# A change to a kernel

A Trainium2 kernel in raw Bass. Each change is traced through the code before it is run; then its result is given, and at the end why.

## The inputs

From the reference program:

~~~python
D_MODEL = 1024
BATCH = 1
SEQ = 1024
DEPTH = 1
DEC_BATCH = 8
DEC_SEQ = 16
PAST_LEN = 256
CHUNK = 64
MIX_W = D_MODEL // 2
HEAD_DIM = 64
LRU_BLOCKS = MIX_W // HEAD_DIM
LRU_BD = MIX_W // LRU_BLOCKS
LRU_CONV = 4
LRU_C = 8.0
SWA_HEADS = MIX_W // HEAD_DIM
SWA_KV = max(1, SWA_HEADS // 4)
WINDOW = 128
WINDOW_CHUNKS = WINDOW // CHUNK
RWKV_HEADS = MIX_W // HEAD_DIM
RWKV_HD = HEAD_DIM
W_LORA = 64
A_LORA = 64
G_LORA = 128
RWKV_COLS = 3 * MIX_W + W_LORA + A_LORA + G_LORA
RWKV_SPLITS = [MIX_W, 2 * MIX_W, 3 * MIX_W, 3 * MIX_W + W_LORA, 3 * MIX_W + W_LORA + A_LORA]
N_BRANCH = 3
SWA_COLS = (SWA_HEADS + 2 * SWA_KV) * HEAD_DIM
IN_COLS = 2 * MIX_W + SWA_COLS + RWKV_COLS + N_BRANCH * D_MODEL
IN_SPLITS = [MIX_W, 2 * MIX_W, 2 * MIX_W + SWA_COLS, 2 * MIX_W + SWA_COLS + RWKV_COLS]
N_MEM = 256
X_HEADS = 4
X_HD = D_MODEL // X_HEADS
D_FF = 11 * D_MODEL // 4
FFN_CONV = 3
RMS_EPS = 1e-6
GN_EPS = 64e-5
NEG = -1e30
~~~

The reference program's inputs, by name, type and shape:

~~~text
x_prompt: float32 [1, 1024, 1024]
x_sample: float32 [8, 16, 1024]
mem_prompt: float32 [1, 256, 1024]
state_lru_conv: float32 [1, 8, 3, 512]
state_lru_h: float32 [1, 8, 512]
cache_swa_k: float32 [1, 8, 128, 2, 64]
cache_swa_v: float32 [1, 8, 128, 2, 64]
state_rwkv_shift: float32 [1, 8, 1, 1792]
state_rwkv: float32 [1, 8, 8, 64, 64]
cache_mem_k: float32 [1, 8, 256, 4, 256]
cache_mem_v: float32 [1, 8, 256, 4, 256]
state_ffn_conv: float32 [1, 8, 2, 5632]
norm_mix: float32 [1, 1024]
w_in: float32 [1, 1024, 6656]
b_gate: float32 [1, 3, 1024]
lru_conv_w: float32 [1, 4, 512]
lru_conv_b: float32 [1, 512]
lru_gate_w: float32 [1, 2, 8, 64, 64]
lru_gate_b: float32 [1, 2, 512]
lru_lambda: float32 [1, 512]
swa_sink: float32 [1, 8]
rwkv_mu: float32 [1, 1792]
rwkv_w0: float32 [1, 512]
rwkv_w2: float32 [1, 64, 512]
rwkv_a0: float32 [1, 512]
rwkv_a2: float32 [1, 64, 512]
rwkv_g2: float32 [1, 128, 512]
rwkv_k_k: float32 [1, 512]
rwkv_k_a: float32 [1, 512]
rwkv_r_k: float32 [1, 8, 64]
rwkv_ln_w: float32 [1, 512]
rwkv_ln_b: float32 [1, 512]
w_branch: float32 [1, 3, 512, 1024]
w_out: float32 [1, 1024, 1024]
norm_x: float32 [1, 1024]
norm_mem: float32 [1, 1024]
w_xq: float32 [1, 1024, 1024]
w_mem_kv: float32 [1, 1024, 2048]
w_xo: float32 [1, 1024, 1024]
norm_ffn: float32 [1, 1024]
w_up: float32 [1, 1024, 5632]
ffn_conv_w: float32 [1, 3, 5632]
w_down: float32 [1, 2816, 1024]
norm_final: float32 [1024]
~~~

## The kernel

This version passes the check below. Parts that the changes do not touch are left out, as marked.

~~~python
from contextlib import ExitStack
import numpy as np
import concourse.bass as bass
from concourse import mybir
F32 = mybir.dt.float32
F32R = mybir.dt.float32r
ALU = mybir.AluOpType
ACT = mybir.ActivationFunctionType
AX = mybir.AxisListType
P = 128
D = 1024
KD = D // P
SEQ = 1024
NB, NS = 8, 16
T = SEQ + NB * NS
TC = 384
NTC = T // TC
TT = T // P
MIX = 512
KM = MIX // P
NH, HD = 8, 64
CH = 64
NCH = SEQ // CH
FF = 2816
KF = FF // P
# ... lines 26 to 29 left out
DEC = float(np.exp(-0.5))
# ... lines 31 to 36 stand in the diff
       ("norm_mem", 8), ("norm_ffn", 8), ("ffn_conv_w", 132), ("norm_final", 8)]
# ... lines 38 to 44 left out
def shape_masks():
# ... lines 46 to 60 left out
    col = np.arange(KM * P)[None, :] + np.zeros((P, 1), int)
# ... lines 62 to 69 left out
MROWS = MRESET + TC + P
# ... lines 71 to 82 stand in the diff
    def sb(self, name, shape, dt=F32):
        return self.ctx.enter_context(self.nc.sbuf_tensor(f"{self.name}_{name}", shape, dt))
    def banks(self, n=8):
        return [self.ctx.enter_context(self.nc.psum_tensor(f"{self.name}_bank{i}", [P, 512], F32)) for i in range(n)]
    def sem(self, name):
        if name not in self.sems:
            self.sems[name] = self.nc.alloc_semaphore(f"{self.name}_{name}")
        return self.sems[name]
class Units:
    def __init__(self, st, tag, tiles):
        self.tiles = tiles
        self.raw = [st.sb(f"{tag}_raw{s}", [P, KD, P]) for s in range(2)]
        self.lo, self.hi = ([st.sb(f"{tag}_{n}{s}", [P, KD, P], F32R) for s in range(2)] for n in ("lo", "hi"))
        self.arrived = [st.sem(f"{tag}_w_arrived{s}") for s in range(2)]
        self.rounded, self.rest = st.sem(f"{tag}_w_rounded"), st.sem(f"{tag}_w_rest")
        self.ready, self.used = st.sem(f"{tag}_unit_ready"), st.sem(f"{tag}_unit_used")
        units = sorted((slots[0], slots[1], j, col, n) for j, (_, _, parts) in enumerate(tiles) for col, n, slots in parts)
        self.units = [(j, col, n) for _, _, j, col, n in units]
        self.half_at = {s: (u, i) for u, unit in enumerate(units) for i, s in enumerate(unit[0:2])}
        self.first = [parts[0][2][0] for _, _, parts in tiles]
        self.last = [parts[-1][2][1] for _, _, parts in tiles]
        self.closed_by = [max(u for u, unit in enumerate(self.units) if unit[0] == j) + 1 for j in range(len(tiles))]
        self.hi_at = {min(self.last[j - 2] + 2, self.first[j] - 2): j for j in range(2, len(tiles))}
        self.lo_at = {s + 1: j for s, j in self.hi_at.items()}
        self.load_at = {s: j + 2 for s, j in self.lo_at.items() if j + 2 < len(tiles)}
# ... lines 108 to 110 left out
    def load(self, eng, j):
        if j >= 2:
            eng.wait_ge(self.rest, j - 1)
        eng.dma_start(self.raw[j % 2][:], self.tiles[j][0]).then_inc(self.arrived[j % 2], 16)
    def split_hi(self, act, j):
        act.wait_ge(self.arrived[j % 2], 16 * (j // 2 + 1))
        if j >= 2:
            act.wait_ge(self.ready, self.closed_by[j - 2])
        act.copy(self.hi[j % 2][:], self.raw[j % 2][:]).then_inc(self.rounded, 1)
    def split_lo(self, dve, j):
        dve.wait_ge(self.rounded, j + 1)
        dve.tensor_tensor(self.lo[j % 2][:], self.raw[j % 2][:], self.hi[j % 2][:].bitcast(F32), ALU.subtract).then_inc(self.rest, 1)
    def bank(self, u, banks):
        return banks[u % len(banks)][:, 0:self.units[u][2]]
    def half(self, pe, slot, operands, banks, x_ready=None):
        if slot not in self.half_at:
            return
        u, second = self.half_at[slot]
        j, col, n = self.units[u]
        xh, xl = operands[self.tiles[j][1]]
# ... lines 131 to 152 left out
    def __init__(self, st, env, io, banks, turned, weighted):
        self.st, self.io, self.banks, self.ident = st, io, banks, env["mask"]("ident")
        self.turned, self.weighted = turned, weighted
        ring = lambda count, name, shape: [st.sb(f"{name}{i}", shape) for i in range(count)]
        self.q, self.k, self.v = ring(self.RING, "q", [P, 4, CH]), ring(self.RING, "k", [P, 2, P]), ring(self.RING, "v", [P, P])
        self.x, self.stat, self.vt = ring(3, "scores", [P, 4, P]), ring(3, "stat", [P, 6, 4]), ring(3, "v_t", [P, P])
        self.pt, self.ob = st.sb("probs_t", [P, 4, P]), ring(2, "attended", [P, 4, CH])
        self.sink, self.sinkq, self.nsink = st.sb("sink", [P, NH]), st.sb("sink_of_row", [P, 4]), st.sb("sink_negated", [P, 4])
# ... lines 161 to 164 left out
        _, nk = self.keys(c)
# ... lines 166 to 170 left out
    def load(self, sp, c):
        S, zt, s = self.st.sem, self.io["z"], c % self.RING
        lo, nk = self.keys(c)
        if c >= self.RING:
            sp.wait_ge(S("scores"), c - self.RING + 1)
        keys = slice(lo, lo + nk)
        arrived = S(f"chunk_in{s}")
        sp.dma_start(self.q[s][:], zt[Z_Q:Z_K, :, c * CH:(c + 1) * CH].rearrange("n p t -> p n t")).then_inc(arrived, 16)
        sp.dma_start(self.k[s][:, 0, 0:nk], zt[Z_K, :, keys]).then_inc(arrived, 16)
        for b in range(2):
            sp.dma_start(self.k[s][64 * b:64 * b + 64, 1, 0:nk], zt[Z_K, 64 - 64 * b:128 - 64 * b, keys]).then_inc(arrived, 16)
        sp.dma_start(self.v[s][:, 0:nk], zt[Z_V, :, keys]).then_inc(arrived, 16)
    def score(self, pe, c):
        S, s = self.st.sem, c % self.RING
# ... lines 185 to 188 left out
        _, nk = self.keys(c)
# ... lines 190 to 194 left out
        S = self.st.sem
        _, nk = self.keys(c)
# ... lines 197 to 203 left out
        S = self.st.sem
        _, nk = self.keys(c)
# ... lines 206 to 214 left out
        S, x, z = self.st.sem, self.x[c % 3], self.stat[c % 3]
        _, nk = self.keys(c)
# ... lines 217 to 225 left out
        S = self.st.sem
# ... lines 227 to 231 left out
        S = self.st.sem
        _, nk = self.keys(c)
# ... lines 234 to 238 left out
        S = self.st.sem
# ... lines 240 to 242 left out
        S = self.st.sem
# ... lines 244 to 251 left out
        S, z = self.st.sem, self.stat[c % 3]
# ... lines 253 to 265 left out
        S, x, z = self.st.sem, self.x[c % 3], self.stat[c % 3]
        _, nk = self.keys(c)
# ... lines 268 to 276 left out
        S = self.st.sem
# ... lines 278 to 284 left out
        banks, GB = [bank(f"dense{i}") for i in range(4)], [bank(f"gate{i}") for i in range(2)]
        SUMS = GB[0]
        S, sb = st.sem, st.sb
        dense, xh, xl, rs = env["dense"], env["xh"], env["xl"], env["rs"]
        vec, masks = env["vec"], env["masks"]
        V = lambda n, k: vec[:, VAT[n] + k:VAT[n] + k + 1]
        cols = lambda c: slice(c * TC, (c + 1) * TC)
# ... lines 292 to 316 left out
        at = lambda times, slot: [f for f in sorted(times) if times[f] == slot]
# ... lines 318 to 678 left out
        S = st.sem
        sb = st.sb
        two = lambda name, shape: [sb(f"{name}{i}", shape) for i in range(2)]
        vec, ident, head = env["vec"], env["mask"]("ident"), env["mask"]("head")
        V = lambda n, k: vec[:, VAT[n] + k:VAT[n] + k + 1]
        wide = lambda n, k: V(n, k).broadcast_to([P, TC])
        dense, rs = env["dense"], env["rs"]
        START, END = env["slots"]["prepare"]
        z_tiles = {j: Z_Q + i for i, j in enumerate(j for j in range(len(dense.tiles)) if START <= dense.first[j] < END and dense.tiles[j][1] == "x")}
        units = {s + 1: u for s, (u, second) in dense.half_at.items() if second and START <= s < END}
        ring_of = {u: i for i, u in enumerate(sorted(units.values()))}
# ... lines 690 to 711 left out
        at = lambda times, h: [x for x in sorted(times) if times[x] == h]
# ... lines 713 to 783 left out
                    pool.tensor_copy(env["decay_end"][:, f, c * TC // CH:(c * TC + n) // CH], d[:, CH - 1:n:CH]).then_inc(S("decay_end"), 1)
                    if n < TC:
                        pool.tensor_copy(env["decay_end"][:, f, NCH:], d[:, n + NS - 1::NS]).then_inc(S("decay_end_sample"), 1)
# ... lines 787 to 1024 left out
    def __init__(self, st, env, io, banks):
        self.st, self.io, self.banks, self.ident = st, io, banks, env["mask"]("ident")
        sb, NK = st.sb, self.NK
        self.q, self.k, self.v = sb("q_all", [P, 4, NB * NS]), sb("k_new", [P, 2, T - SEQ + P]), sb("v_new", [P, T - SEQ + P])
        self.qs = sb("q_by_sample", [P, NB, 4, NS])
        self.sink, self.ob = sb("sink_of_line", [P, 1]), sb("attended_sample", [P, 4, NB * NS])
        self.kc, self.vc = sb("k_sample", [P, 2, NB, NK]), sb("v_sample", [NK, NB, P])
        self.x, self.stat, self.pt = sb("scores_sample", [P, NB, NK + 1]), sb("stat_sample", [P, 3, NB]), sb("probs_t_sample", [NK, NB, P])
# ... lines 1033 to 1035 left out
    def sem(self, name):
        return self.st.sem("sample_" + name)
    def load(self, eng):
        S, io, zt = self.sem, self.io, self.io["z"]
        eng.dma_start(self.q[:], zt[Z_Q:Z_K, :, SEQ:T].rearrange("n p t -> p n t")).then_inc(S("qkv_in"), 16)
        eng.dma_start(self.k[:, 0], zt[Z_K, :, SEQ - P:T]).then_inc(S("qkv_in"), 16)
        for b in range(2):
            eng.dma_start(self.k[64 * b:64 * b + 64, 1], zt[Z_K, 64 - 64 * b:128 - 64 * b, SEQ - P:T]).then_inc(S("qkv_in"), 16)
        eng.dma_start(self.v[:], zt[Z_V, :, SEQ - P:T]).then_inc(S("qkv_in"), 16)
        eng.dma_start(self.sink[:], io["sink_lines"]).then_inc(S("qkv_in"), 16)
        eng.dma_start(self.kc[:, :, :, NS:self.NK], io["swa_k"]).then_inc(S("cache_in"), 16)
        eng.dma_start(self.vc[NS:self.NK], io["swa_v"]).then_inc(S("cache_in"), 16)
    def store_caches(self, eng):
        S, io = self.sem, self.io
# ... lines 1050 to 1054 left out
        S = self.sem
# ... lines 1056 to 1058 left out
        S, q, k = self.sem, self.q, self.k
# ... lines 1060 to 1065 left out
        S = self.sem
# ... lines 1067 to 1071 left out
        S = self.sem
# ... lines 1073 to 1076 left out
        S, NK = self.sem, self.NK
# ... lines 1078 to 1093 left out
        S, NK, x, z = self.sem, self.NK, self.x, self.stat
# ... lines 1095 to 1105 left out
        S = self.sem
# ... lines 1107 to 1109 left out
        S, NK, x, z = self.sem, self.NK, self.x, self.stat
# ... lines 1111 to 1117 left out
        S, NK = self.sem, self.NK
# ... lines 1119 to 1123 left out
        S, NK = self.sem, self.NK
# ... lines 1125 to 1127 left out
        S = self.sem
# ... lines 1129 to 1135 left out
        S = self.sem
# ... lines 1137 to 1140 left out
def stage_windows(nc, env, io):
    with Stage(nc, "windows") as st:
# ... lines 1143 to 1145 left out
        S, sb = st.sem, st.sb
        dense, ms = env["dense"], env["mem_rs"]
# ... lines 1148 to 1152 left out
        units = {s + 1: u for s, (u, second) in dense.half_at.items() if second and START <= s < END}
# ... lines 1154 to 1158 left out
        at = lambda times, h: [x for x in sorted(times) if times[x] == h]
        with nc.Block() as block:
# ... lines 1161 to 1189 left out
                sp.wait_ge(sample.sem("stored"), 16 * 4)
# ... lines 1191 to 1236 left out
            def _(pe):
                operands = {"mem": (env["mem_hi"], env["mem_lo"])}
                for h in SLOTS:
# ... lines 1240 to 1252 left out
                        sample.turn(pe, h - TURN)
# ... lines 1254 to 1260 stand in the diff
        OUT, NRM = bank("attended"), bank("norm")
# ... lines 1262 to 1265 left out
        dense, rs = env["dense"], env["rs"]
        START, END = env["slots"]["delta"]
# ... lines 1268 to 1274 stand in the diff
        KBt = two("K_B_tok", [P, 2, W4])
# ... lines 1276 to 1287 left out
        OT = two("o", t4)
        X, U = st.sb("X", [P, W4]), st.sb("U", [P, W4])
        dev2 = dev = st.sb("dev", t4)
        Sx, Stmp = st.sb("state", half), st.sb("state_sum", half)
        S0c = keys[:].rearrange("p q w n t -> p (q w n t)").rearrange("p (n b v) -> p n b v", n=KM, b=NB)
        LAST = TT - 1
        X0T, O0 = (AR[(LAST + 1) % 3][:, :, w, :] for w in range(2))
        S = st.sem
        mask, vec = env["mask"], env["vec"]
# ... lines 1297 to 1316 left out
        with nc.Block() as block:
            @block.sync
            def _(eng):
# ... lines 1320 to 1333 left out
                def load_bonus(n):
                    if n:
                        eng.wait_ge(S("branch_out"), n)
                    for w in range(2):
# ... lines 1338 to 1344 stand in the diff
                    if h - 2 in emptied_at:
                        store_gates(emptied_at[h - 2])
                def store_gates(u):
# ... lines 1348 to 1359 stand in the diff
                        load_bonus(n)
                    for q in range(9):
                        fill(r, q, dense_at)
                    if 1 <= r + 1 < TT:
                        load_tokens(r + 1)
                    if r + 2 < TT:
                        load_tile(r + 2)
# ... lines 1367 to 1386 stand in the diff
            @block.scalar
            def _(act):
# ... lines 1389 to 1393 left out
                def sigmoid(u):
                    act.wait_ge(dense.used, u + 1)
# ... lines 1396 to 1404 left out
                def copy_l(t):
# ... lines 1406 to 1408 left out
                    for s in range(2):
                        act.copy(LL[:, s].rearrange("p w n t -> p (w n t)"), INV[:, s, :]).then_inc(S("L"), 1)
                def deviation2(n):
                    act.wait_ge(S("centred"), n + 1)
                    act.activation(dev2[:], OT[n % 2][:], ACT.Square).then_inc(S("dev2"), 1)
                def deviation(n):
                    act.wait_ge(S("var"), n + 1)
                    act.activation(flat(dev[:]), NRM[:], ACT.Sqrt, scale=1.0 / HD, bias=env["eps"][:, 1:2]).then_inc(S("dev"), 1)
# ... lines 1417 to 1423 stand in the diff
                    for ct in range(KM):
                        o = OT[n % 2][:, ct]
                        act.activation(o, o, ACT.Identity, scale=vb1("rwkv_ln_w", ct), bias=vb1("rwkv_ln_b", ct)).then_inc(S("affine"), 1)
                for r in ROUNDS:
# ... lines 1428 to 1474 left out
                    for q in (12, 13, 14):
# ... lines 1476 to 1481 stand in the diff
# ... lines 1482 to 1486 left out
                def dense_at(h):
                    if h in emptied_at:
                        empty(emptied_at[h])
                    if h in dense.lo_at:
                        dense.split_lo(dve, dense.lo_at[h])
                def empty(u):
                    _, col, n = dense.units[u]
# ... lines 1494 to 1500 stand in the diff
                    tt(by_head(X[rows(c), :]), XU[rows(c), :, 0:KM * HD].rearrange("p s (n v) -> p s n v", n=KM),
                       by_head(Z1[b % 2][rows(c), :]), ALU.add).then_inc(S("X_added"), 1)
                def new_state(b, c):
                    n = 2 * b + c
                    dve.wait_ge(S("S_update"), n + 1)
# ... lines 1506 to 1508 left out
                    tt(Sx[:], Stmp[:], env["decay_end"][:, :, n:n + 1].broadcast_to(half), ALU.mult).then_inc(S("state"), 1)
# ... lines 1510 to 1537 left out
                def mask_rows(part, src):
                    if part:
                        dve.wait_ge(S("S_update"), NCH + 1)
                    else:
                        dve.wait_ge(S("U_copied"), NCH + 1)
                    for s in range(NB):
                        dve.tensor_scalar(Um[:, s, :], src[:], env["sample_rows"][:, s:s + 1], None, ALU.mult).then_inc(S("row_masked"), 1)
# ... lines 1545 to 1551 stand in the diff
                def sample_state():
                    dve.wait_ge(S("S_update"), NCH + 2)
                    for ct, src in enumerate((INV[:, 0], INV[:, 1], NRM[:], XU[:, 1])):
                        bk = src.rearrange("p (b v) -> p b v", b=NB)
                        link(tt(S0c[:, ct], S0c[:, ct], bk, ALU.add))
                        tt(S0c[:, ct], S0c[:, ct], env["decay_end"][:, ct, NCH:].rearrange("p (b o) -> p b o", o=1).broadcast_to([P, NB, HD]),
                           ALU.mult).then_inc(S("state_sample"), 1)
                for r in ROUNDS:
# ... lines 1560 to 1637 left out
                        merge(t, 4)
# ... lines 1639 to 1644 stand in the diff
                operands = {"x": (env["xh"], env["xl"])}
# ... lines 1646 to 1648 left out
                col = lambda p, n=HD: slice(p * n, (p + 1) * n)
# ... lines 1650 to 1854 left out
    def __init__(self, st, tag, tiles, uses, raw, split):
        self.tiles, self.raw, self.hi, self.lo = tiles, raw[0], split[0], split[1]
        self.raw_of, self.split_of = raw[1], split[2]
        self.upto = [sum(uses[:j + 1]) for j in range(len(uses))]
        self.before_raw, self.before_split, self.turn = [], [], []
        for j in range(len(tiles)):
            same = [i for i in range(j) if self.raw_of(i) == self.raw_of(j)]
            self.before_raw.append(same[-1] if same else None)
            self.turn.append(len(same) + 1)
            same = [i for i in range(j) if self.split_of(i) == self.split_of(j)]
            self.before_split.append(same[-1] if same else None)
        self.arrived = [st.sem(f"{tag}_w_arrived{s}") for s in range(len(self.raw))]
        self.rounded, self.rest, self.done = st.sem(f"{tag}_w_rounded"), st.sem(f"{tag}_w_rest"), st.sem(f"{tag}_unit_done")
    def load(self, eng, j):
        if j >= len(self.tiles):
            return
        (src, kt), r = self.tiles[j], self.raw_of(j)
        if self.before_raw[j] is not None:
            eng.wait_ge(self.rest, self.before_raw[j] + 1)
        eng.dma_start(self.raw[r][:, 0:kt], src).then_inc(self.arrived[r], 16)
    def split_hi(self, act, j):
        if j >= len(self.tiles):
            return
        kt, r, s = self.tiles[j][1], self.raw_of(j), self.split_of(j)
        act.wait_ge(self.arrived[r], 16 * self.turn[j])
        if self.before_split[j] is not None:
            act.wait_ge(self.done, self.upto[self.before_split[j]])
        act.copy(self.hi[s][:, 0:kt], self.raw[r][:, 0:kt]).then_inc(self.rounded, 1)
    def split_lo(self, dve, j):
        if j >= len(self.tiles):
            return
        kt, r, s = self.tiles[j][1], self.raw_of(j), self.split_of(j)
        dve.wait_ge(self.rounded, j + 1)
        dve.tensor_tensor(self.lo[s][:, 0:kt], self.raw[r][:, 0:kt], self.hi[s][:, 0:kt].bitcast(F32), ALU.subtract).then_inc(self.rest, 1)
    def multiply(self, pe, j, bank, operand, k0, start, stop, before=None):
# ... lines 1890 to 1904 left out
R1_AT, R2_AT, PIECES_AT, W_AT, RS_AT, KEPT_AT, SMALL_AT, LATE_KIB = 0, 72, 144, 169.5, 193.5, 198, 202, 206.5
R2_CHUNK = 24
W_MORE_AT = R2_AT + 2 * R2_CHUNK + 12
class Late(Stage):
    def __init__(self, nc, name, base):
        super().__init__(nc, name)
        self.base = base
    def at(self, kib, name, shape, dt=F32):
        return self.nc.alloc_sbuf_tensor_at(f"{self.name}_{name}", shape, dt, offset=self.base + int(kib * 1024))
def late_weights(late):
    part = lambda n, kib, dt: late.at(kib, f"w_{n}", [P, KD, P], dt)
    raw = [part("raw0", W_AT, F32), part("raw1", W_AT + 4, F32), part("raw2", W_MORE_AT, F32)]
    hi = [part("hi0", W_AT + 8, F32R), part("hi1", W_AT + 16, F32R), part("hi2", W_MORE_AT + 4, F32R)]
    lo = [part("lo0", W_AT + 12, F32R), part("lo1", W_AT + 20, F32R), part("lo2", W_MORE_AT + 8, F32R)]
# ... lines 1919 to 1925 stand in the diff
    order = [(kind, f) for f in range(KD) for kind in (0, 1)] + [(2, f) for f in range(KD)] + [("out", f) for f in range(KD)]
    Q_ORDER = (2, 0, 1)
    units = [(kind, f, c) for kind, f in order for c in range(NTC)] + [("q", f, c) for c in Q_ORDER for f in range(KD)]
    tile_of = [n // NTC for n in range(len(order) * NTC)] + [len(order) + i for i in range(NTC * KD)]
    at = {key: n for n, key in enumerate(units)}
# ... lines 1931 to 1933 left out
    LAST = qu(KD)
    weight = lambda kind, f: (io["w_out"][f], KD) if kind == "out" else (io["w_branch"][kind * KD + f], KM)
    tiles = [weight(kind, f) for kind, f in order] + [(io["w_xq"][f], KD) for c in Q_ORDER for f in range(KD)]
    ring = lambda j: j % 2 if j < qt(KD) else (0, 1, 2)[(j - qt(KD)) % 3]
    raws, hi, lo = env["late_weights"]
    W = Weights(st, "w", tiles, [NTC] * len(order) + [1] * (NTC * KD), (raws, ring), (hi, lo, ring))
# ... lines 1940 to 1943 left out
    INS, OUTS_, RAWS = 5, 3, 6
    pieces = st.at(PIECES_AT, "pieces", [P, INS + OUTS_ + 3 + RAWS, TC])
    ins, outs = (lambda i: pieces[:, i % INS]), (lambda o: pieces[:, INS + o % OUTS_])
    tmp, raw = (lambda i: pieces[:, INS + OUTS_ + i % 3]), (lambda r: pieces[:, INS + OUTS_ + 3 + r % RAWS])
    roots = st.at(RS_AT, "rs", [P, NTC, TC])
    sq, sumsq, rs = tmp, (lambda c: raw(c)), (lambda c: roots[:, c])
    masks = env["late_masks"]
    ident, ones = masks[:, 0:P], masks[:, P:2 * P]
# ... lines 1952 to 1979 left out
    dense = lambda n: banks[bank_no[n]][:, 0:TC]
# ... lines 1981 to 1994 left out
    operand_of = {0: lambda k, c: (R1[:, k, cols(c)], R1[:, KM + k, cols(c)]), 1: lambda k, c: (R1[:, 2 * KM + k, cols(c)], R1[:, 3 * KM + k, cols(c)]),
                  2: lambda k, c: (R2[:, c, k], R2[:, c, KM + k]), "out": lambda k, c: (R1[:, k, cols(c)], R1[:, KD + k, cols(c)]),
                  "q": lambda k, c: (R2[:, c, k], R2[:, c, KD + k])}
    branch_no = lambda br, c, k: br * NTC * KM + c * KM + k
    branch = [(br, c, k) for br in range(3) for c in range(NTC) for k in range(KM)]
    SPLIT_AT = {-1: branch[0:4], 0: branch[4:8], 1: branch[8:12], 2: branch[12:16], 3: branch[16:20], 4: branch[20:24]}
# ... lines 2001 to 2005 left out
    def emptied(eng, n):
        kind, f, c = units[n]
        if kind == "q":
# ... lines 2009 to 2020 stand in the diff
                sp.wait_ge(S("taken"), i - INS + 1)
            if what == "partial":
                n = out_no(1, f, c)
                sp.wait_ge(S(f"stored{n % OUTS_}"), 16 * (n // OUTS_ + 1))
            src = {"gate": lambda: io["gates"][f, :, cols(c)], "partial": lambda: io["partial"][:, f, cols(c)],
# ... lines 2026 to 2035 left out
        def load_group(g):
# ... lines 2037 to 2043 left out
            for j in range(NB // 2):
# ... lines 2045 to 2047 left out
# ... lines 2048 to 2059 stand in the diff
            if n >= 2 and units[n - 2][0] in (1, "out"):
# ... lines 2061 to 2065 left out
            if opens(n):
                if n == LAST:
                    sp.wait_ge(W.done, through(KD - 1))
# ... lines 2069 to 2075 stand in the diff
                sp.dma_start(kv[:, KD:], io["kv"][:, KD:]).then_inc(S("values_in"), 16)
        for i in range(KD + 3, 2 * KD + 5):
            W.load(sp, qt(i))
# ... lines 2079 to 2102 left out
    def gpsimd(pool):
        pool.wait_ge(S("branch_rest"), len(branch))
        for n in range(at["out", 0, 0], Q0):
# ... lines 2106 to 2110 left out
            else:
                pool.wait_ge(S("added"), i - 2)
                pool.tensor_tensor(sumsq(c), sumsq(c), sq(i), ALU.add).then_inc(S("added"), 1)
# ... lines 2114 to 2118 left out
# ... lines 2119 to 2128 stand in the diff
                act.wait_ge(W.done, at[2, 0, 0])
            act.copy(R1[:, f, cols(c)], tmp(c)).then_inc(S("merged_rounded"), 1)
        def output_row(f, c):
# ... lines 2132 to 2136 left out
            act.activation(R2[:, c, f], outs(n), ACT.Copy, scale=V("norm_x", f)).then_inc(S("x_rounded"), 1)
            if i >= 3:
                act.wait_ge(S("added"), i - 2)
# ... lines 2140 to 2146 stand in the diff
            act.copy(v[:, m, f:f + 512], banks[5 + n % 2][:]).then_inc(S("v_copied"), 1)
        def exponentials(u):
            act.wait_ge(S("centred"), u + 1)
            act.activation(s_[u % 3][:], s_[u % 3][:], ACT.Exp, scale=SC).then_inc(S("exp"), 1)
        def copy_probs(u):
            act.wait_ge(S("probs_turned"), u + 1)
            for n in range(2):
                act.copy(pt[:, 2 * n:2 * n + 2].rearrange("p h m t -> p (h m t)"), banks[2 + n][:]).then_inc(S("probs_t"), 1)
# ... lines 2155 to 2184 left out
        def copy_samples():
            i = len(out_no_of)
            r = i % 2
            act.wait_ge(S(f"out_stored{r}"), 16 * (i // 2))
            for n in range(2):
                act.wait_ge(S("samples_turned"), n + 1)
                act.copy(o[r][:, 4 * n:4 * n + 4], dt_(n)).then_inc(S("out_copied"), 1)
            act.wait_ge(S("out_copied"), 2 * i + 2)
            act.dma_start(io["xo"][:, :, SEQ:T], o[r][:]).then_inc(S(f"out_stored{r}"), 16)
# ... lines 2194 to 2207 stand in the diff
            elif kind == "out":
                output_row(f, c)
            if n - 1 in SUMS_AT:
                root(SUMS_AT[n - 1])
# ... lines 2212 to 2264 left out
    def vector(dve, ffn_step):
        tt, stt = dve.tensor_tensor, dve.scalar_tensor_tensor
        steps = [0]
        def link(ins):
            steps[0] += 1
# ... lines 2270 to 2280 stand in the diff
            if n >= OUTS_:
                dve.wait_ge(S(f"stored{n % OUTS_}"), 16 * (n // OUTS_))
        def inverse(c):
            i = SUMMED.index(c)
            dve.wait_ge(S("root"), i + 1)
            dve.reciprocal(rs(c), rs(c)).then_inc(S("inverse"), 1)
# ... lines 2287 to 2362 left out
        def first_rest(u):
            t = UNIT_TILE[u]
            if t == 0:
                dve.wait_ge(S("added"), KD * NTC)
                dve.wait_ge(S("summed"), NTC)
            for n in range(2):
# ... lines 2369 to 2377 stand in the diff
                    operand_lo(n - 2)
                    inverse(2)
                    empty(n - 1)
                else:
                    empty(n - 1)
# ... lines 2383 to 2389 stand in the diff
                inverse(SUMS_AT[n - 2])
        W.split_lo(dve, qt(10))
        empty_q(8)
        W.split_lo(dve, qt(11))
# ... lines 2394 to 2444 left out
    def tensor(pe, ffn_step):
        def sums(c):
            i = SUMMED.index(c)
            pe.wait_ge(S("masks_in"), 16)
# ... lines 2449 to 2455 stand in the diff
                emptied(pe, before_in_bank[n])
            before = None
            if f == 0:
                name, count = {0: ("branch_rest", lambda k: branch_no(0, c, k)), 1: ("branch_rest", lambda k: branch_no(1, c, k)),
                               2: ("branch_rest", lambda k: branch_no(2, c, k)), "out": ("merged_rest", lambda k: row(k, c)),
                               "q": ("x_rest", lambda k: row(k, c))}[kind]
                before = lambda k: pe.wait_ge(S(name), count(k) + 1)
# ... lines 2463 to 2616 left out
        weigh(8)
# ... lines 2618 to 2624 stand in the diff
    def unit(key, ws):
        units.append(key)
        tiles_of.append(range(len(tiles), len(tiles) + len(ws)))
        tiles.extend(ws)
    for c in range(NTC):
        for f in range(KD):
            unit(("xo", c, f, 0), [(io["w_xo"][f], KD)])
        for p in range(KF):
            for s in range(2):
                unit(("up", c, p, s), [(io["w_up"][p + s * KF], KD)])
        for f in range(KD):
            unit(("down", c, f, 0), [(io["w_down"][f][:, k0:k0 + n, :], n) for k0, n in PARTS])
    return units, tiles_of, tiles
def ffn_programs(st, mix, banks, env, io):
    SUMS = banks[7]
    S, vec = st.sem, env["vec"]
    V = lambda n, k: vec[:, VAT[n] + k:VAT[n] + k + 1]
    units, tiles_of = env["ffn_units"]
    N = len(units)
    at = {key: n for n, key in enumerate(units)}
    done_at = lambda n: tiles_of[n][-1] + 1
    W, E = env["ffn_weights"], env["ffn_operands"]
    h_at = lambda part, k: 1.5 * k if part == "hi" else 33 + 1.5 * k if k < 12 else 84 + 1.5 * (k - 12)
    H = [[st.at(h_at(part, k), f"h_{part}{k}", [P, TC], F32R) for k in range(KF)] for part in ("hi", "lo")]
    XT = st.at(52, "xt", [P, KD, TC])
    RAW = 4
    raw = st.at(102, "raw", [P, RAW, TC])
    spare = raw[:].rearrange("p n t -> p (n t)")
    state = spare[:, 0:2 * KF * NB * 2].rearrange("p (f b k) -> p f b k", f=2 * KF, k=2)
# ... lines 2654 to 2663 left out
    sq, sumsq, rs = rows("square", SMALL_AT + 1.5, SMALL_AT + 3), rows("sum", PIECES_AT + 24, 130), rows("rs", 99, 100.5)
    ones = env["late_masks"][:, P:2 * P]
    padded = lambda x: x[:, 2 + BODY:PAD].rearrange("p (b s) -> p b s", b=NB)
    by_sample = lambda x: x.rearrange("p (b s) -> p b s", b=NB)
    cols = lambda c: slice(c * TC, (c + 1) * TC)
# ... lines 2669 to 2671 left out
    dense = lambda n: banks[bank_no[n]][:, 0:TC]
# ... lines 2673 to 2965 left out
    def tensor(pe):
# ... lines 2967 to 3003 left out
# ... lines 3004 to 3013 stand in the diff
            def _(sp):
                load_row, step, finish = ffn["sync"](sp)
                mix["sync"](sp, load_row, step)
# ... lines 3017 to 3051 left out
def input_tiles(st, in_tiles, start, io):
# ... lines 3053 to 3064 left out
    for i in range(2 * KD):
        if i < early:
            part = (begin + 36 + 2 * i, begin + 37 + 2 * i)
        elif i < early + held:
            part = (after + 2 * (i - early), after + 2 * (i - early) + 1)
        else:
            part = (after + CARRY + 4 * (i - early - held), after + CARRY + 4 * (i - early - held) + 2)
# ... lines 3072 to 3074 left out
    for i, f in enumerate(range(Z_G, Z_N)):
        tiles.append((io["w_in"][f], "x", three(begin + 6 * i)))
    slots["delta"] = (begin, begin + 6 * (Z_N - Z_G))
    return Units(st, "win", tiles), slots
def hybrid_stream_step(nc, io):
# ... lines 3080 to 3104 stand in the diff
               "sample_rows": masks[:, MROWS:MHEADS],
               "heads_of": lambda f: masks[:, MHEADS + f * NH:MHEADS + (f + 1) * NH],
               "heads_to": lambda f: masks[0:NH, MHEADS + KM * NH + f * P:MHEADS + KM * NH + (f + 1) * P]}
        pairs = [(kind, f) for g in range(KM) for kind, f in (("rw", 2 * g), ("rw", 2 * g + 1), ("lx", g), ("ly", g))]
        env["in_tiles"] = pairs + [("rw", f) for f in range(2 * KM, NRW)]
        start = {"rw": Z_RW, "lx": Z_LX, "ly": Z_LY}
# ... lines 3111 to 3117 stand in the diff
                env["mem_hi"], env["mem_lo"] = (hold(f"mem_{n}", [P, KD, NMEM], F32R) for n in ("hi", "lo"))
                env["mem_rs"] = hold("mem_rs", [P, NMEM], F32)
                env["carried"] = [early.enter_context(nc.psum_tensor(f"carried{i}", [P, 512], F32)) for i in range(2)]
# ... lines 3121 to 3124 left out
def lay_out(i):
    c = np.ascontiguousarray
    feat = lambda x: c(x.T.reshape(-1, P, x.shape[0]).transpose(1, 0, 2))
    tiles = lambda w: c(w.reshape(w.shape[0] // P, P, w.shape[1] // P, P).transpose(2, 1, 0, 3))
# ... lines 3129 to 3189 left out
~~~

## The check

Each version is built for the chip and then run in the instruction-level simulator with its race detector on. The run must end, and the outputs must be finite and agree with the reference within bounds. A version can fail by a data race, a semaphore race, a deadlock, NaN or inf, wrong values, a read of memory that it has not written, or a refusal by the build. The simulator fills memory that was never written with NaN and refuses most reads of bytes that still belong to an earlier tile.

## Change 1, to the kernel above

~~~diff
--- before.py
+++ after.py
@@ -31,6 +31,7 @@
 Z_LX, Z_LY, Z_Q, Z_K, Z_V, Z_RW, Z_G, Z_N = 0, 4, 8, 12, 13, 14, 28, 52
 NRW = Z_G - Z_RW
 CARRY = 4
+GATES = 3
 VEC = [("norm_mix", 8), ("b_gate", 24), ("lru_conv_w", 16), ("lru_conv_b", 4), ("lru_gate_b", 8),
        ("lru_lambda", 4), ("rwkv_mu", 14), ("rwkv_w0", 4), ("rwkv_a0", 4), ("rwkv_k_k", 4),
        ("rwkv_k_a", 4), ("rwkv_r_k", 4), ("rwkv_ln_w", 4), ("rwkv_ln_b", 4), ("norm_x", 8),
@@ -71,12 +72,15 @@
 MHEADS = MROWS + NB
 MW = MHEADS + KM * (NH + P)
 class Stage:
-    def __init__(self, nc, name):
-        self.nc, self.name, self.ctx, self.sems = nc, name, ExitStack(), {}
+    def __init__(self, nc, name, within=None):
+        self.nc, self.name, self.ctx, self.sems, self.within = nc, name, ExitStack(), {}, within
     def __enter__(self):
         self.ctx.__enter__()
         return self
     def __exit__(self, *e):
+        if self.within:
+            self.within.sems |= {f"{self.name}_{n}": sem for n, sem in self.sems.items()}
+            return self.ctx.__exit__(*e)
         self.nc.clear_and_free_semaphores(list(self.sems.values()))
         self.nc.all_engine_barrier()
         return self.ctx.__exit__(*e)
@@ -1254,7 +1258,8 @@
                     if h in (WEIGH, WEIGH + 1):
                         sample.weigh(pe, h - WEIGH)
 def stage_delta(nc, env, io):
-    with Stage(nc, "delta") as st:
+    late, first = env["late"], env["late_first"]
+    with Stage(nc, "delta", env["shared"]) as st:
         two_banks = lambda name: st.ctx.enter_context(nc.psum_tensor(f"{st.name}_{name}", [P, 2, 512], F32))
         bank = lambda name: st.ctx.enter_context(nc.psum_tensor(f"{st.name}_{name}", [P, 512], F32))
         INV, XU = two_banks("inverse"), two_banks("solve")
@@ -1268,7 +1273,6 @@
         gate_tile = {j: i for i, j in enumerate(j for j in range(len(dense.tiles)) if START <= dense.first[j])}
         emptied_at = {s + 1: u for s, (u, second) in dense.half_at.items() if second and START <= s < END}
         ring_of = {u: i for i, u in enumerate(sorted(emptied_at.values()))}
-        GATES = 3
         gates = [st.sb(f"gates{i}", [P, TC]) for i in range(GATES)]
         AR = [st.sb(f"AR_{i}", [P, KM, 2, P]) for i in range(3)]
         Vt = [st.sb(f"V_tok_{i}", [P, W4]) for i in range(3)]
@@ -1338,7 +1342,7 @@
                         eng.dma_start(BG[:, w], io["features"][4 + w, :, :, n * P:(n + 1) * P]).then_inc(S("bonus_in"), 16)
                 def store_branch(n):
                     eng.wait_ge(S("branch_out"), n + 1)
-                    eng.dma_start(io["branch"][2, :, :, n * P:(n + 1) * P], OT[n % 2][:]).then_inc(S(f"out_stored{n % 2}"), 16)
+                    eng.dma_start(io["branch"][2, :, :, n * P:(n + 1) * P], OT[n % 2][:]).then_inc(late.sem(f"delta_out_stored{n % 2}"), 16)
                 def dense_at(h):
                     if h in dense.load_at:
                         dense.load(eng, dense.load_at[h])
@@ -1348,12 +1352,15 @@
                     j, col, n = dense.units[u]
                     i = ring_of[u]
                     eng.wait_ge(S("gates"), i + 1)
-                    eng.dma_start(io["gates"][gate_tile[j], :, col:col + n], gates[i % GATES][:]).then_inc(S(f"gates_stored{i % GATES}"), 16)
+                    eng.dma_start(io["gates"][gate_tile[j], :, col:col + n], gates[i % GATES][:]).then_inc(late.sem(f"delta_gates_stored{i % GATES}"), 16)
                 load_tile(0)
                 load_tokens(0)
                 load_tile(1)
                 for r in ROUNDS:
                     n = r - 2
+                    if n == LAST:
+                        eng.wait_ge(S("S_update"), NCH + 2)
+                        first["sync"](eng)
                     if is_tile(n - 1):
                         store_branch(n - 1)
                     if is_tile(n):
@@ -1367,20 +1374,16 @@
                     if r == LAST:
                         eng.wait_ge(S("KG"), TT)
                         eng.dma_start(S0c, io["s0"]).then_inc(S("state0_in"), 16)
+                    if r == LAST + 2:
+                        store_branch(LAST)
+                        eng.wait_ge(S("state"), NCH)
+                        eng.dma_start(io["o_state_p"], Sx[:]).then_inc(late.sem("delta_states_stored"), 16)
+                        eng.wait_ge(S("state_sample"), KM)
+                        eng.dma_start(io["o_state_s"], S0c).then_inc(late.sem("delta_states_stored"), 16)
                     for q in range(9, 15):
                         fill(r, q, dense_at)
                 for h in range(END, END + 3):
                     dense_at(h)
-                store_branch(LAST)
-                eng.wait_ge(S("state"), NCH)
-                eng.dma_start(io["o_state_p"], Sx[:]).then_inc(S("stored"), 16)
-                eng.wait_ge(S("state_sample"), KM)
-                eng.dma_start(io["o_state_s"], S0c).then_inc(S("stored"), 16)
-                eng.wait_ge(S("stored"), 16 * 2)
-                for slot in range(GATES):
-                    eng.wait_ge(S(f"gates_stored{slot}"), 16 * (len(ring_of) // GATES))
-                for slot in range(2):
-                    eng.wait_ge(S(f"out_stored{slot}"), 16 * ((TT + 1 - slot) // 2))
             @block.gpsimd
             def _(pool):
                 pool.memset(Sx[:], 0.0).then_inc(S("state_zero"), 1)
@@ -1417,7 +1420,7 @@
                 def attended(b):
                     act.wait_ge(S("O_part"), 2 * b + 2)
                     if b >= 2:
-                        act.wait_ge(S(f"out_stored{b % 2}"), 16 * (b // 2))
+                        act.wait_ge(late.sem(f"delta_out_stored{b % 2}"), 16 * (b // 2))
                     act.copy(flat(OT[b % 2][:]), OUT[:]).then_inc(S("o"), 1)
                 def affine(n):
                     act.wait_ge(S("normed"), n + 1)
@@ -1476,6 +1479,8 @@
                         fill(r, q, dense_at)
                 for h in range(END, END + 2):
                     dense_at(h)
+                act.wait_ge(dense.used, len(dense.units))
+                first["scalar"](act)
             @block.vector
             def _(dve):
                 steps = [0]
@@ -1494,7 +1499,7 @@
                     i = ring_of[u]
                     dve.wait_ge(dense.ready, u + 1)
                     if i >= GATES:
-                        dve.wait_ge(S(f"gates_stored{i % GATES}"), 16 * (i // GATES))
+                        dve.wait_ge(late.sem(f"delta_gates_stored{i % GATES}"), 16 * (i // GATES))
                     tt(gates[i % GATES][:], dense.bank(u, dense_banks), rs[:, col:col + n], ALU.mult).then_inc(dense.used, 1)
                 def add_x(b, c):
                     dve.wait_ge(S("X"), 2 * b + c + 1)
@@ -1545,7 +1550,7 @@
                 def sample_attended(b):
                     dve.wait_ge(S("O_part"), NCH + 1)
                     dve.wait_ge(S("X0T_copied"), 4)
-                    dve.wait_ge(S(f"out_stored{b % 2}"), 16 * (b // 2))
+                    dve.wait_ge(late.sem(f"delta_out_stored{b % 2}"), 16 * (b // 2))
                     for c, src in enumerate((OUT[:], XU[:, 0, :])):
                         part = src.rearrange("p (n t) -> p n t", n=KM)[:, :, chunk(c)]
                         tt(OT[b % 2][:, :, chunk(c)], part, O0[:, :, chunk(c)], ALU.add).then_inc(S("o_sample"), 1)
@@ -1639,6 +1644,7 @@
                     for q in (13, 14):
                         fill(r, q, dense_at)
                 dense_at(END)
+                first["vector"](dve)
             @block.tensor
             def _(pe):
                 mm_ = lambda *a, **k: pe.matmul(*a, skip_group_check=True, **k)
@@ -1919,7 +1925,6 @@
     return raw, hi, lo
 def mix_programs(st, banks, env, io):
     NBK = 7
-    SUMS = banks[NBK]
     S, vec = st.sem, env["vec"]
     V = lambda n, k: vec[:, VAT[n] + k:VAT[n] + k + 1]
     cols = lambda c: slice(c * TC, (c + 1) * TC)
@@ -2009,12 +2014,34 @@
             eng.wait_ge(S("q"), n - Q0 + 1)
         else:
             eng.wait_ge(S("taken"), piece_of[units[n]] + 1)
+    def load_branch(sp, br, c, k):
+        r = branch_no(br, c, k)
+        if r >= RAWS:
+            sp.wait_ge(S("branch_rest"), r - RAWS + 1)
+        sp.dma_start(raw(r), io["branch"][br, :, k, cols(c)]).then_inc(S(f"branch_in{r % RAWS}"), 16)
+    def branch_hi(act, br, c, k):
+        r = branch_no(br, c, k)
+        act.wait_ge(S(f"branch_in{r % RAWS}"), 16 * (r // RAWS + 1))
+        act.copy(operand_of[br](k, c)[0], raw(r)).then_inc(S("branch_rounded"), 1)
+    def branch_lo(dve, br, c, k):
+        r = branch_no(br, c, k)
+        dve.wait_ge(S("branch_rounded"), r + 1)
+        hi, lo = operand_of[br](k, c)
+        dve.tensor_tensor(lo, raw(r), hi.bitcast(F32), ALU.subtract).then_inc(S("branch_rest"), 1)
+    def first_sync(sp):
+        W.load(sp, 0)
+        for b in branch[0:6]:
+            load_branch(sp, *b)
+        W.load(sp, 1)
+    def first_scalar(act):
+        W.split_hi(act, 0)
+        for b in SPLIT_AT[-1]:
+            branch_hi(act, *b)
+    def first_vector(dve):
+        W.split_lo(dve, 0)
+        for b in SPLIT_AT[-1]:
+            branch_lo(dve, *b)
     def sync(sp, load_row, ffn_step):
-        def load_branch(br, c, k):
-            r = branch_no(br, c, k)
-            if r >= RAWS:
-                sp.wait_ge(S("branch_rest"), r - RAWS + 1)
-            sp.dma_start(raw(r), io["branch"][br, :, k, cols(c)]).then_inc(S(f"branch_in{r % RAWS}"), 16)
         def load_piece(i):
             what, f, c = incoming[i]
             if i >= INS:
@@ -2048,12 +2075,10 @@
                 else:
                     src, dst = io["mem_v"][b][:, :, half * D // 2:(half + 1) * D // 2], slot[:].rearrange("p (m f) -> p m f", m=2)
                 sp.dma_start(dst, src).then_inc(S(f"group_in{r}"), 16)
-        W.load(sp, 0)
-        for b in branch[0:6]:
-            load_branch(*b)
-        W.load(sp, 1)
         for b in branch[6:12]:
-            load_branch(*b)
+            load_branch(sp, *b)
+        for name, count in env["delta_stores"]:
+            sp.wait_ge(S(name), count)
         sp.dma_start(masks[:], io["masks"][:, 0:2 * P]).then_inc(S("masks_in"), 16)
         loaded = 0
         for n in range(LAST + 1):
@@ -2069,7 +2094,7 @@
                 W.load(sp, tile_of[n] + 2)
             for b in branch[12 + 4 * n:16 + 4 * n] if n < 3 else branch[20 + n:21 + n]:
                 if n < 3 or n >= 4:
-                    load_branch(*b)
+                    load_branch(sp, *b)
             if n == qu(1):
                 sp.wait_ge(W.done, OUT_DONE)
                 sp.dma_start(kv[:, 0:KD], io["kv"][:, 0:KD]).then_inc(S("keys_in"), 16)
@@ -2119,10 +2144,6 @@
         for a in range(2):
             pool.tensor_copy(qm[:, :, a::2, a * NS:(a + 1) * NS], per_sample[:, :, a::2]).then_inc(S("q_masked"), 1)
     def scalar(act, ffn_step):
-        def branch_hi(br, c, k):
-            r = branch_no(br, c, k)
-            act.wait_ge(S(f"branch_in{r % RAWS}"), 16 * (r // RAWS + 1))
-            act.copy(operand_of[br](k, c)[0], raw(r)).then_inc(S("branch_rounded"), 1)
         def merged_hi(f, c):
             act.wait_ge(S("taken"), piece_of[2, f, c] + 2)
             if f == 0 and c == 0:
@@ -2140,7 +2161,7 @@
             act.activation(sq(i), outs(n), ACT.Square).then_inc(S("squared"), 1)
         def root(c):
             act.wait_ge(S("summed"), SUMMED.index(c) + 1)
-            act.activation(rs(c), SUMS[:, 0:TC], ACT.Sqrt, scale=1.0 / D, bias=env["eps"][:, 0:1]).then_inc(S("root"), 1)
+            act.activation(rs(c), banks[NBK][:, 0:TC], ACT.Sqrt, scale=1.0 / D, bias=env["eps"][:, 0:1]).then_inc(S("root"), 1)
         def copy_values(n):
             m, f = n // 2, (n % 2) * 512
             act.wait_ge(S("v_turned"), n + 1)
@@ -2194,14 +2215,11 @@
         def split_first(j):
             act.wait_ge(W.done, through(21 + j))
             FW.split_hi(act, j)
-        W.split_hi(act, 0)
-        for b in SPLIT_AT[-1]:
-            branch_hi(*b)
         for n in range(LAST + 1):
             if opens(n):
                 W.split_hi(act, tile_of[n] + 1)
             for b in SPLIT_AT.get(n, []):
-                branch_hi(*b)
+                branch_hi(act, *b)
             kind, f, c = units[n - 1] if n else (None, 0, 0)
             if kind == 2:
                 merged_hi(f, c)
@@ -2270,11 +2288,6 @@
             ins.then_inc(S("dve_step"), 1)
             dve.wait_ge(S("dve_step"), steps[0])
         up = lambda x: x.rearrange("p (h o) -> p h o", o=1).broadcast_to([P, XH, NMEM])
-        def branch_lo(br, c, k):
-            r = branch_no(br, c, k)
-            dve.wait_ge(S("branch_rounded"), r + 1)
-            hi, lo = operand_of[br](k, c)
-            tt(lo, raw(r), hi.bitcast(F32), ALU.subtract).then_inc(S("branch_rest"), 1)
         def taken(i):
             dve.wait_ge(S(f"piece_in{i % INS}"), 16 * (i // INS + 1))
         def free_out(n):
@@ -2369,9 +2382,8 @@
                 dve.wait_ge(S("first_rounded"), 2 * t + n + 1)
                 hi, lo = (e[:, 4 * n:4 * n + 4, t * P:(t + 1) * P] for e in E[0])
                 tt(lo, dt_(n), hi.bitcast(F32), ALU.subtract).then_inc(S("first_rest"), 1)
-        W.split_lo(dve, 0)
-        for b in SPLIT_AT[-1]:
-            branch_lo(*b)
+        for slot in range(2):
+            dve.wait_ge(S(f"delta_out_stored{slot}"), dict(env["delta_stores"])[f"delta_out_stored{slot}"])
         for n in range(LAST + 1):
             if n:
                 if n - 1 == Q0:
@@ -2383,7 +2395,7 @@
                     if n >= 2:
                         operand_lo(n - 2)
             for b in SPLIT_AT.get(n, []):
-                branch_lo(*b)
+                branch_lo(dve, *b)
             if opens(n):
                 W.split_lo(dve, tile_of[n] + 1)
             if n - 2 in SUMS_AT and n - 2 != Q0:
@@ -2449,7 +2461,7 @@
             pe.wait_ge(S("added"), (KD - 1) * NTC + c + 1)
             if i:
                 pe.wait_ge(S("root"), i)
-            pe.matmul(SUMS[:, 0:TC], ones, sumsq(c), start=True, stop=True).then_inc(S("summed"), 1)
+            pe.matmul(banks[NBK][:, 0:TC], ones, sumsq(c), start=True, stop=True).then_inc(S("summed"), 1)
         def multiply(n):
             kind, f, c = units[n]
             if before_in_bank[n] is not None:
@@ -2618,7 +2630,8 @@
         ffn_step(6)
         turn_samples()
         ffn_step(7)
-    return {"sync": sync, "gpsimd": gpsimd, "scalar": scalar, "vector": vector, "tensor": tensor}
+    first = {"sync": first_sync, "scalar": first_scalar, "vector": first_vector}
+    return first, {"sync": sync, "gpsimd": gpsimd, "scalar": scalar, "vector": vector, "tensor": tensor}
 PARTS = [(0, 8), (8, 8), (16, 6)]
 def ffn_units(io):
     units, tiles, tiles_of = [], [], []
@@ -3004,10 +3017,10 @@
         return step, lambda: sums("down", NTC - 1)
     return {"sync": sync, "gpsimd": gpsimd, "scalar": scalar, "vector": vector, "tensor": tensor}
 def stage_late(nc, env, io):
-    base = env["late_base"]
-    with Late(nc, "mix", base) as st, Late(nc, "ffn", base) as fst:
-        banks = [st.ctx.enter_context(nc.psum_tensor(f"late_bank{i}", [P, 512], F32)) for i in range(8)]
-        mix, ffn = mix_programs(st, banks, env, io), ffn_programs(fst, st, banks, env, io)
+    mix, banks = env["mix"], env["late_banks"]
+    with env["late"] as st, Late(nc, "ffn", env["late_base"]) as fst:
+        banks += [st.ctx.enter_context(nc.psum_tensor(f"late_bank{i}", [P, 512], F32)) for i in range(8)]
+        ffn = ffn_programs(fst, st, banks, env, io)
         N = len(env["ffn_units"][0])
         with nc.Block() as block:
             @block.sync
@@ -3080,25 +3093,30 @@
     for name, shape in SCRATCH.items():
         io[name] = nc.dram_tensor(f"scratch_{name}", shape, F32, kind="Internal").ap() if name not in io else io[name]
     with nc.sbuf_tensor("vec", [P, NVEC], F32) as vec, nc.sbuf_tensor("eps", [P, 2], F32) as eps:
+        env = {"vec": vec, "eps": eps}
+        with nc.sbuf_tensor("late_place", [P, int(LATE_KIB * 256)], F32):
+            env["late_base"] = nc.sbuf_base - int(LATE_KIB * 1024)
+        shared = Late(nc, "ffn_shared", env["late_base"])
+        units, tiles_of, tiles = ffn_units(io)
+        env["ffn_units"] = units, tiles_of
+        raw, hi, lo = env["late_weights"] = late_weights(shared)
+        three = lambda j: (j + 1) % 3
+        env["ffn_weights"] = Weights(shared, "w", tiles, [1] * len(tiles), (raw, three), (hi, lo, three))
+        env["ffn_operands"] = [[shared.at(kib, f"x_{part}{n}", [P, KD, TC], F32R) for kib, part in zip(places, ("hi", "lo"))]
+                               for n, places in enumerate(((PIECES_AT, PIECES_AT + 12), (108, 72)))]
+        env["late_masks"] = shared.at(SMALL_AT, "masks", [P, 2 * P])
+        env["late"], env["late_banks"] = Late(nc, "mix", env["late_base"]), []
+        env["delta_stores"] = [(f"delta_gates_stored{i}", 16 * NTC * (Z_N - Z_G) // GATES) for i in range(GATES)] + \
+            [(f"delta_out_stored{i}", 16 * ((TT + 1 - i) // 2)) for i in range(2)] + [("delta_states_stored", 16 * 2)]
+        first, env["mix"] = mix_programs(env["late"], env["late_banks"], env, io)
         with nc.sbuf_tensor("masks", [P, MW], F32) as masks:
-            branches(nc, io, vec, eps, masks)
-        env = {"vec": vec, "eps": eps}
-        with nc.sbuf_tensor("late", [P, int(LATE_KIB * 256)], F32):
-            env["late_base"] = nc.sbuf_base - int(LATE_KIB * 1024)
-            with Late(nc, "ffn_shared", env["late_base"]) as shared:
-                units, tiles_of, tiles = ffn_units(io)
-                env["ffn_units"] = units, tiles_of
-                raw, hi, lo = env["late_weights"] = late_weights(shared)
-                three = lambda j: (j + 1) % 3
-                env["ffn_weights"] = Weights(shared, "w", tiles, [1] * len(tiles), (raw, three), (hi, lo, three))
-                env["ffn_operands"] = [[shared.at(kib, f"x_{part}{n}", [P, KD, TC], F32R) for kib, part in zip(places, ("hi", "lo"))]
-                                       for n, places in enumerate(((PIECES_AT, PIECES_AT + 12), (108, 72)))]
-                env["late_masks"] = shared.at(SMALL_AT, "masks", [P, 2 * P])
-                stage_late(nc, env, io)
-def branches(nc, io, vec, eps, masks):
+            branches(nc, io, vec, eps, masks, env["late"], first)
+        with nc.sbuf_tensor("late", [P, int(LATE_KIB * 256)], F32), shared:
+            stage_late(nc, env, io)
+def branches(nc, io, vec, eps, masks, late, first):
     with ExitStack() as ctx:
         sb = lambda n, s: ctx.enter_context(nc.sbuf_tensor(n, s, F32))
-        env = {"vec": vec, "masks": masks, "eps": eps,
+        env = {"vec": vec, "masks": masks, "eps": eps, "late": late, "late_first": first,
                "mask": lambda n: masks[:, MASKS.index(n) * P:(MASKS.index(n) + 1) * P],
                "squares": lambda n, k: masks[:, MSQ + SQUARES.index(n) * CH:MSQ + (SQUARES.index(n) + k) * CH],
                "resets": [masks[:, MRESET:MRESET + TC], masks[:, MRESET + TC:MROWS]],
@@ -3111,7 +3129,7 @@
         with nc.sbuf_tensor("x_hi", [P, KD, T], F32R) as xh, nc.sbuf_tensor("x_lo", [P, KD, T], F32R) as xl, \
                 nc.sbuf_tensor("x_rs", [P, T], F32) as rs, nc.sbuf_tensor("decay_end", [P, KM, NCH + NB], F32) as ends, \
                 Stage(nc, "win") as shared:
-            env |= {"xh": xh, "xl": xl, "rs": rs, "decay_end": ends}
+            env |= {"xh": xh, "xl": xl, "rs": rs, "decay_end": ends, "shared": shared}
             env["dense"], env["slots"] = input_tiles(shared, env["in_tiles"], start, io)
             with ExitStack() as early:
                 hold = lambda n, shape, dt: early.enter_context(nc.sbuf_tensor(n, shape, dt))
~~~

### Trace

1. Hunks in order.
   - `GATES = 3` becomes a module constant.
   - `Stage` gains `within`. Such a stage passes its semaphores to the outer stage and leaves without clear or barrier.
   - `stage_delta` runs within `env["shared"]` ("win"). Store semaphores `out_stored`, `gates_stored` and `stored` become `delta_*` semaphores of `late`.
   - Sync: at `n == LAST` it waits `S_update` and issues `first["sync"]`. The last branch store and both state stores move before slots 9 to 14 of round `LAST + 2`. The final waits go.
   - Scalar, vector: `first[...]` is appended to each program.
   - `mix_programs`: `SUMS` becomes `banks[NBK]`. Branch helpers are hoisted, the first loads and splits become `first_*`, and waits on `delta_stores` are added.
   - `stage_late` fills the `banks` list late. `late_base` comes from a temporary tensor.

2. Do the counts of the moved store waits hold? For gates, `16 * NTC * (Z_N - Z_G) // GATES` is 16·3·24/3 = 384, which is 24 stores per slot. There are 24 gate tiles with three parts each, so 72 units and `i % 3` gives 24 per slot. For out slots, `(TT + 1 - i) // 2` with TT = 9 gives 5 and 4; tiles 0,2,4,6,8 and 1,3,5,7 match. For states, two DMAs add 32, and `16 * 2` is waited. The names agree: `late.sem("delta_out_stored0")` and `S("delta_out_stored0")` use the same dictionary, because `S = st.sem` with `st = env["late"]`. The counts close.

3. Could a clear race with an increment? `within.sems |=` hands the delta semaphores to "win", whose exit clears them and holds the barrier. Stores still in flight then increment only `late` semaphores, which "win" does not own. The input DMAs of delta (`bonus_in`, `state0_in`, dense `arrived`) feed compute that must consume them. The late semaphores are cleared at the end of `with env["late"]`, after `sp` has waited all six `delta_*` counts. Key prefixes `delta_` keep names from colliding.

4. Which DRAM does the early work read? `first_sync` loads `branch[0:6]`: (0,0,0..3) and (0,1,0..1), all of `io["branch"][0]`, made by an earlier stage. Delta writes only `branch[2]`, first loaded as `branch[24]`. `branch[6:12]` is still branch 0, and the `delta_stores` waits stand before everything later on `sp`, the loads of `io["gates"]` included. The skill's DMA page orders DMAs only through the full completion count, and that is what these waits use. This closes.

5. Where do the early writes land, from `late_base`?
   - Branch raws: 144 + 11·1.5 = 160.5 up to 169.5 KiB.
   - `raw0`, `raw1`: 169.5 to 177.5. `hi0`: 177.5 to 181.5. `lo0`: 181.5 to 185.5.
   - `R1[:, k, 0:384]` for k = 0..3: 0–1.5, 4.5–6, 9–10.5, 13.5–15. The lo parts start at 18 KiB and end at 33.
   
   The temporary `late_place` sits where `masks` is placed next, so the R1 writes hit `masks` and `x_hi`.

6. Are `x_hi` and the masks dead when they are overwritten? Scalar executes `act.wait_ge(dense.used, len(dense.units))` first. `used` follows `dve.wait_ge(dense.ready, u + 1)`, so every product reading `x_hi` is complete. For masks, `affine(LAST)` stands earlier in the scalar program and waits `normed`, which depends on `var` from TensorE; `sample_rows` is read in `mask_rows`, ahead of the last increment of `S_update`. Vector's lo writes follow `branch_rounded`. No printed read of a mask comes after these points.

7. Are the bytes at 160.5 to 185.5 KiB dead after `S_update >= 18`? Before delta's own buffers come masks, 36 + 36 KiB of x, 4.5 of rs, a small `decay_end` and 24 of `Units`: about 101 KiB plus masks. Gates add 4.5, AR 12, `V_tok` 6, `K_B_tok` 8. The middle buffers are left out, then come `o` (4), X, U, dev (6) and two state tiles (2). The early window therefore seems to fall in the middle group, but its names and sizes are in left-out lines. `OT`, `Sx` and `S0c` are still live then, and their exact offsets cannot be formed. No overlap is shown.

8. Is a store source overwritten after the block? `OT` stores may be in flight. Vector waits both `delta_out_stored` counts before its loop, which writes `lo1` at 189.5 to 193.5. Scalar's `hi1` at 185.5 to 189.5 has no such wait. If `OT` reached below 189.5 it would race; the printed lines do not place it there. Gate buffers lie in the R2 range, 72 to 144; R2's branch-2 operands come from loads behind the `sp` waits. `Sx` is near the top, and the masks load at 202 also follows the waits.

9. Can the moved waits deadlock? Sync in round 10 stops at `store_branch(LAST)`, `state >= 16` and `state_sample >= 4` before slot 9. Were dense slots still active, sync would have stored the gates emptied up to slot 6. Vector could empty three more units (two slots apart) with three gate buffers, so up to about slot 12. Vector prints `merge(t, 4)` and then `for q in (13, 14)`, so if the output work precedes these it does not need the stalled stores. A fourth empty would need them. Also, delta has 6·24 = 144 slots against 11 rounds of 15 if all are used, so dense work may end before round 10. The place of `S_update` 18 within the round is left out. `delta_out_stored0` for b = 8 needs 4 stores, the last for tile 6, issued at r = 9 before the new wait. No printed cycle forms.

10. Does early construction work? `mix_programs` is called with `banks = []`; `SUMS` was made lazy, and the printed uses are inside functions or lambdas. `env` already holds `vec`, `eps`, `late_weights`, `late_masks`, `ffn_units`, `ffn_weights` and `ffn_operands`. `banks += [...]` extends the same list object. `first, env["mix"]` matches the new pair returned. `dict(env["delta_stores"])` has both out keys. The `late` tensor is later allocated at the same place.

11. Are the split increments unbroken? `branch_rounded` and `branch_rest` reach 4 in delta and continue from `SPLIT_AT[0]`. `load_branch` of r = 6 waits `branch_rest >= 1` and r = 9 waits 4, both met by the early splits; r = 10 waits 5, supplied by `SPLIT_AT[0]` at n = 0, which vector reaches after `delta_out_stored`, whose DMAs were issued earlier. `W.load(1)` waits for nothing, and `W.split_hi(1)` comes at n = 0.

12. Weighing: semaphore counts, DRAM order and construction close. What stays open is the placement of live delta buffers against 160.5–189.5 KiB (a race, if any) and the timing of the sync stall (a deadlock, if any). The riskiest new access is the early DMA into the late raw pieces, guarded by `eng.wait_ge(S("S_update"), NCH + 2)`. With no fault in printed lines, the forecast is a pass, with a data race as the main rival.

Verdict before the run: it passes the check (chance of passing: 66 in 100).

### Result

The version passed the check.

## Why change 1 passed

A near version deadlocked:

~~~text
DeadlockException: Deadlock detected!
simulate(): machine quiescent with 49 timeline(s) still parked — deadlock:
  core 0 I-14609: parked on SemWait { wait: SyncWait { sync_type: semaphore, id: 117, ant_name: Some("win_win_unit_used"), wait_mode: sem_ge_imm, wait_value: Some(161), wait_reg: None }, receive_overhead_ns: 29 }
  cor
~~~

From that version to this one:

~~~diff
--- before.py
+++ after.py
@@ -1551,5 +1551,5 @@
                     dve.wait_ge(S("O_part"), NCH + 1)
                     dve.wait_ge(S("X0T_copied"), 4)
-                    dve.wait_ge(S(f"out_stored{b % 2}"), 16 * (b // 2))
+                    dve.wait_ge(late.sem(f"delta_out_stored{b % 2}"), 16 * (b // 2))
                     for c, src in enumerate((OUT[:], XU[:, 0, :])):
                         part = src.rearrange("p (n t) -> p n t", n=KM)[:, :, chunk(c)]
~~~

The easiest break is a renamed semaphore with one waiter left behind. `store_branch` now increments `late.sem(f"delta_out_stored{n % 2}")`, and nothing printed increments the old delta-stage `out_stored0` any more. There are two waiters in the delta block, `attended` on ScalarE and `sample_attended` on VectorE, and both were moved to the new name.

The near version differs only in `sample_attended`, which still has `dve.wait_ge(S(f"out_stored{b % 2}"), 16 * (b // 2))`. For the sample tile, b = 8, this asks for 64 on a semaphore that stays at 0. VectorE stops there.

The message's first line is a wait for `win_win_unit_used` to reach 161. VectorE makes those increments in `empty`, through `.then_inc(dense.used, 1)`, so this parked wait is likely a consequence and not the origin. The cut message does not print the `out_stored` wait itself.

In the passing version the 64 is met by the stores of tiles 0, 2, 4 and 6. The last of these is issued in round 9, before the new `S_update` wait of round 10, so it does not depend on the waiting instruction. The deciding rule comes from the code: a wait must name a semaphore that some instruction raises to its value.

The trace in hindsight. The forecast was right. Step 2 matched the new names and counts (5 and 4 stores), and step 9 recounted the sample wait: "needs 4 stores, the last for tile 6, issued at r = 9". That is the exact wait which the near version breaks, though the trace did not consider an old name left behind.

Step 7 (live delta buffers against the early window), step 8's placement of the gate buffers and `OT`, and step 9's timing of the stall rested on left-out lines or a guess. The pass shows no race reported and no deadlock in the simulator for those doubts, but not the offsets, and it settles nothing about the chip.

To carry over. When a semaphore moves to another owner or name, list every increment and every wait under the old name, including the special case for the last tile, and check that each moved wait's count is reached by increments issued without needing the waiter.
